# A change to a kernel

A Trainium2 kernel in Tile. Each change is traced through the code before it is run; then its result is given, and at the end why.

## The inputs

From the reference program:

~~~python
D_MODEL = 1024
BATCH = 1
SEQ = 512
DEPTH = 2
GRID_W = 64
CTX_LEN = 256
N_MIXERS = 2
N_ATTN_LAYERS = (DEPTH + N_MIXERS - 1) // N_MIXERS
N_RET_LAYERS = DEPTH // N_MIXERS
HEAD_DIM = 64
N_HEADS = D_MODEL // HEAD_DIM
N_KV_HEADS = N_HEADS // 4
GQA_GROUP = N_HEADS // N_KV_HEADS
WINDOW = 128
ATTN_BLOCK = 128
ATTN_PROJ = (N_HEADS + 2 * N_KV_HEADS) * HEAD_DIM
RET_HEADS = D_MODEL // 256
RET_QK_DIM = D_MODEL // RET_HEADS
RET_V_DIM = 2 * D_MODEL // RET_HEADS
RET_VWIDTH = 2 * D_MODEL
RET_CHUNK = 128
RET_PROJ = 2 * D_MODEL + 2 * RET_VWIDTH
D_FF = -(-8 * D_MODEL // (3 * 256)) * 256
ROPE_BASE = 10000.0
EPS = 1e-6
NEG_INF = -1e30
kernel_name = 'hybrid_swa_sink_retention_dit'
_drawn_inputs = setup_inputs
def setup_inputs(seed: int = 0) -> dict:
    key = jax.random.key(seed)
    ks = jax.random.split(key, 19)
    f32 = jnp.float32
    def nrm(k, shape, scale):
        return jax.random.normal(k, shape, f32) * scale
    gamma = 1.0 - 2.0 ** (-5.0 - np.arange(RET_HEADS))
    decay_init = jnp.asarray(np.log(gamma / (1.0 - gamma)), dtype=f32)
    return {
        'x': nrm(ks[0], (BATCH, SEQ, D_MODEL), 1.0),
        'c': nrm(ks[1], (BATCH, D_MODEL), 1.0),
        'ctx': nrm(ks[2], (BATCH, CTX_LEN, D_MODEL), 1.0),
        'c_ctx': nrm(ks[3], (D_MODEL,), 1.0),
        'ada_w': nrm(ks[4], (DEPTH, D_MODEL, 6 * D_MODEL), 0.5 * D_MODEL ** -0.5),
        'ada_b': nrm(ks[5], (DEPTH, 6 * D_MODEL), 0.02),
        'norm1_g': 1.0 + nrm(ks[6], (DEPTH, D_MODEL), 0.02),
        'norm2_g': 1.0 + nrm(ks[7], (DEPTH, D_MODEL), 0.02),
        'ffn_w_in': nrm(ks[8], (DEPTH, D_MODEL, 2 * D_FF), D_MODEL ** -0.5),
        'ffn_w_out': nrm(ks[9], (DEPTH, D_FF, D_MODEL), D_FF ** -0.5),
        'attn_w_qkv': nrm(ks[10], (N_ATTN_LAYERS, D_MODEL, ATTN_PROJ), D_MODEL ** -0.5),
        'attn_q_norm': 1.0 + nrm(ks[11], (N_ATTN_LAYERS, HEAD_DIM), 0.02),
        'attn_k_norm': 1.0 + nrm(ks[12], (N_ATTN_LAYERS, HEAD_DIM), 0.02),
        'attn_sink': nrm(ks[13], (N_ATTN_LAYERS, N_HEADS), 0.5),
        'attn_w_o': nrm(ks[14], (N_ATTN_LAYERS, N_HEADS * HEAD_DIM, D_MODEL), (N_HEADS * HEAD_DIM) ** -0.5),
        'ret_w_qkvg': nrm(ks[15], (N_RET_LAYERS, D_MODEL, RET_PROJ), D_MODEL ** -0.5),
        'ret_decay_logit': decay_init[None, None, :] + nrm(ks[16], (N_RET_LAYERS, 2, RET_HEADS), 0.01),
        'ret_gn_g': 1.0 + nrm(ks[17], (N_RET_LAYERS, RET_VWIDTH), 0.02),
        'ret_w_o': nrm(ks[18], (N_RET_LAYERS, RET_VWIDTH, D_MODEL), RET_VWIDTH ** -0.5),
    }
def setup_inputs(seed=0):
    import zlib
    import numpy as np
    out = dict(_drawn_inputs(seed))
    spreads = {}
    factors = {'norm1_g': 7.681,
     'norm2_g': 6.412,
     'attn_q_norm': 8.0,
     'attn_k_norm': 8.0,
     'attn_sink': 8.0,
     'ret_gn_g': 8.0}
    for name, (base, spread) in spreads.items():
        noise = np.random.default_rng([zlib.crc32(name.encode()), seed]).standard_normal(out[name].shape)
        drawn = base * np.exp(spread * noise) if base else spread * noise
        out[name] = jnp.asarray(drawn.astype(out[name].dtype))
    for name, factor in factors.items():
        out[name] = (out[name] * factor).astype(out[name].dtype)
    return out
~~~

## The kernel

This version passes the check below. Parts that the changes do not touch are left out, as marked.

~~~python
import math
from contextlib import ExitStack
import concourse.bass as bass
import concourse.tile as tile
from concourse import mybir
from concourse._compat import with_exitstack
F32 = mybir.dt.float32
F32R = mybir.dt.float32r
BF16 = mybir.dt.bfloat16
AF = mybir.ActivationFunctionType
ALU = mybir.AluOpType
P = 128
# ... lines 13 to 15 left out
SC = 256
# ... lines 17 to 42 left out
def dit_kernel(ctx, tc, xT, cT, crow, small, consts, masks, tabs0, tabs1, jtab, adaQ, adaN, adaT, wst, out):
    nc = tc.nc
    mult, add, sub = ALU.mult, ALU.add, ALU.subtract
# ... lines 46 to 50 left out
    rp = ctx.enter_context(tc.tile_pool(name="rp", bufs=1, reuse_waits="tile"))
    psJ = ctx.enter_context(tc.tile_pool(name="psJ", bufs=1, reuse_waits="tile", space=PSUM))
    def T(pool, cols, tag, bufs, dt=F32):
        return pool.tile([P, cols], dt, tag=tag, bufs=bufs, name=tag)
# ... lines 55 to 75 left out
    def after(ins, others):
        for o in others:
            tc.add_manual_dep(ins.ins, o.ins.name, order, reason="table set turn")
    def ln_exp_turn():
        pre = nc.scalar.preload_act_table_set("natural_log_exp_and_others")
        after(pre, turn["silu"])
        turn.update(pre=pre, lnexp=[], silu=[])
    def lnexp(*args, **kw):
        ins = nc.scalar.activation(*args, **kw)
        after(ins, [turn["pre"]])
        turn["lnexp"].append(ins)
        return ins
    def silu(out_, in_):
        ins = nc.scalar.activation(out_, in_, AF.Silu)
        after(ins, turn["silu"][:1] or turn["lnexp"])
        turn["silu"].append(ins)
# ... lines 92 to 102 left out
        bufs = own
# ... lines 104 to 109 left out
    def next_w(pool, own=2, raw=None, behind=(), low=()):
        raw = raw or w_raw()
        hi, lo = w_parts(pool, own)
        after(nc.scalar.copy(hi, raw), behind)
        after(nc.vector.tensor_tensor(lo, raw, hi, op=sub), low)
        return hi, lo
    def mm3(o, w, x, first, last, behind=()):
        whi, wlo = w
        xhi, xlo = x
        after(nc.tensor.matmul(o, whi, xhi, start=first, stop=False), behind)
# ... lines 120 to 124 left out
    def project_pair(ws, hs, os, between=None, at=2):
        for k in range(KT):
            for w, o in zip(ws, os):
                ins = mm3(o, (w[0][:, k * P:(k + 1) * P], w[1][:, k * P:(k + 1) * P]), hs[k], k == 0, k == KT - 1)
            if k == at and between:
                between([ins])
# ... lines 131 to 152 left out
    def neg_half_rstd(y, z, tot, count):
        first = lnexp(y, tot, AF.Ln, scale=1.0 / count, bias=eps)
        lnexp(y, y, AF.Exp, scale=-0.5)
        square = nc.scalar.activation(z, y, AF.Square, scale=0.5 / math.sqrt(count))
        nc.vector.scalar_tensor_tensor(z, tot, count * EPS, z, add, mult)
# ... lines 158 to 160 left out
    def add_square(s, k, t, c=slice(None), eng=nc.vector, tmp=t_sq, fresh=True):
# ... lines 162 to 166 left out
        ins = nc.scalar.activation(sq, t[:, c], AF.Square)
        eng.tensor_tensor(ssq[s][:, c], ssq[s][:, c], sq, op=add)
        return ins
    def rms(s, c=slice(None), bank=pj, behind=()):
        y = ssq[s][:, c]
        n = y.shape[1]
        tot = bank()[:, :n]
        after(nc.tensor.matmul(tot, ones, y, start=True, stop=True), behind)
        return neg_half_rstd(y, t_sq(n), tot, D)
# ... lines 176 to 185 left out
    def modulate(l, s, which, k, res, h, c=slice(None), t=None, behind=()):
# ... lines 187 to 189 left out
        after(nc.vector.scalar_tensor_tensor(t, res[k][:, c], acol[l, s, which][:, k:k + 1], y, mult, mult), behind)
# ... lines 191 to 199 left out
        return h, last
    def gated_add(s, l, part, d, o, res):
        return nc.vector.scalar_tensor_tensor(res[d], o, mods[l, s][:, part, d:d + 1], res[d], mult, add)
    def cond_rows(pool):
        cr = T(pool, 2048, "crow", 1)
        nc.sync.dma_start(cr, crow.broadcast_to([P, 2048]))
        for i in range(2):
            silu(cr[:, i * 1024:(i + 1) * 1024], cr[:, i * 1024:(i + 1) * 1024])
        return cr
    def ada_tile(l, part, d, streams, cr, behind, room, w=None):
        j = part * 8 + d
        if w is None:
            w = T(room, 1024, "adaw", 1 if l else 3)
        (nc.gpsimd if l else nc.sync).dma_start(w, adaT[l, j])
        for s in streams:
            junk = T(rp, 1024, "y0", 1, BF16) if l else T(room, 1024, "junk", 1, BF16)
            after(nc.vector.tensor_tensor_reduce(junk, w, cr[:, s * 1024:(s + 1) * 1024], 1.0,
                                                 sm_t[:, C_ADAB + l * 48 + j:C_ADAB + l * 48 + j + 1], mult, add,
                                                 mods[l, s][:, part, d:d + 1]), behind)
    A = ExitStack()
    psA = A.enter_context(tc.tile_pool(name="psA", bufs=1, reuse_waits="tile", space=PSUM))
    hpool[0] = A.enter_context(tc.tile_pool(name="hA", bufs=1, reuse_waits="tile", side="right"))
    pT = lambda: T(psA, 512, "pT", 2)
    pO = lambda: T(psA, 512, "pO", 1)
    def cond_columns(pool):
        t = T(pool, 256, "ccol", 1).rearrange("p (k c) -> p k c", c=32)
        nc.vector.memset(t, 0.0)
        silu(t[:, :, 0:2], sm_t[:, C_C:C_C + 16].rearrange("p (k s) -> p k s", s=2))
        return t
    ccol = cond_columns(hpool[0])
    ln_exp_turn()
    def unit_load(u):
        w = []
        for kk in range(4):
            w.append(T(st_p, 1024, "adan", 8))
            nc.sync.dma_start(w[kk], adaN[u, kk])
        return [t[:, a * 512:(a + 1) * 512] for t in w for a in range(2)]
    def ada_unit(u, w, bank=pT, ccol=ccol):
        part, d0 = u // 2, u % 2 * 4
        o = bank()[:, 0:P]
        for k in range(KT):
            for j in range(4):
                nc.tensor.matmul(o[32 * j:32 * j + 32, :], ccol[:, k, :], w[k][:, j * P:(j + 1) * P],
                                 start=k == 0, stop=k == KT - 1)
        rows = t_sq(P)
        nc.scalar.copy(rows, o)
        def finish():
            t = bank()[:, 0:P]
            nc.tensor.transpose(t, rows, ident)
            tv = t.rearrange("p (j c) -> p c j", c=32)
            for s in range(2):
                nc.vector.tensor_tensor(mods[0, s][:, part, d0:d0 + 4], tv[:, s, :],
                                        sm_t[:, C_ADAB + 4 * u:C_ADAB + 4 * u + 4], op=add)
        return finish
    def ada_quarter_load(q):
        w = [T(st_p, 1024, "adan", 8) for _ in range(4)]
        for i in (2, 3, 0, 1) if q == 0 else range(4):
            nc.sync.dma_start(w[i], adaQ[q, i // 2, i % 2])
        return w
    def quarter_product(o, w, part, ks):
        for k2 in ks:
            for j in range(4):
                k = 2 * k2 + j // 2
                c0 = (k % 4) * 256 + j % 2 * P
                nc.tensor.matmul(o[32 * j:32 * j + 32, part * P:(part + 1) * P], ccol[:, k, :],
                                 w[2 * part + k // 4][:, c0:c0 + P], start=k2 == 0, stop=k2 == 3)
    def quarter_columns(q, t, s, parts=(0, 1)):
        tv = t.rearrange("p (f h d c) -> p c h f d", f=2, h=2, d=2)
        bias = sm_t[:, C_ADAB:C_ADAB + 16].rearrange("p (f d) -> p f d", f=2)[:, :, 2 * q:2 * q + 2]
        f = slice(parts[0], parts[-1] + 1)
        col = mods[0, s][:, f, 2 * q:2 * q + 2]
        nc.vector.tensor_tensor(col, tv[:, s, 0, f], bias[:, f], op=add)
        nc.vector.tensor_tensor(col, tv[:, s, 1, f], col, op=add)
        if 1 in parts:
            fold_gain(0, s, 0, 2 * q, 2 * q + 2)
    def first_quarter(w, norm, fill):
        o, t = pT()[:, 0:256], pT()[:, 0:256]
        def turn(part, rows):
            nc.tensor.transpose(t[:, part * P:(part + 1) * P], rows, ident)
        quarter_product(o, w, 1, range(4))
# ... lines 280 to 287 stand in the diff
        turn(0, shifts)
        return lambda: quarter_columns(0, t, 0, (0,)), lambda: quarter_columns(0, t, 1)
    def ada_quarter(q, w, fill):
        o = pT()[:, 0:256]
        for part in range(2):
            quarter_product(o, w, part, range(4))
        rows = t_sq(256)
        nc.scalar.copy(rows, o)
        fill()
        t = pT()[:, 0:256]
        for part in range(2):
            nc.tensor.transpose(t[:, part * P:(part + 1) * P], rows[:, part * P:(part + 1) * P], ident)
        quarter_columns(q, t, 0)
        return lambda: quarter_columns(q, t, 1)
    AK = ExitStack()
    akv = AK.enter_context(tc.tile_pool(name="akv", bufs=1, reuse_waits="tile"))
    psS = ExitStack()
    ps_v = psS.enter_context(tc.tile_pool(name="psS", bufs=1, reuse_waits="tile", space=PSUM))
    St = ExitStack()
    st_p = St.enter_context(tc.tile_pool(name="st", bufs=1, reuse_waits="tile"))
    h, raw = [[], []], []
    quarters = [slice(256 * i, 256 * i + 256) for i in range(4)]
    HEAD, BACK = slice(0, 512), slice(512, 1024)
    def key_room():
        return [T(akv, 512, "k", 8) for _ in range(2)]
    def raw_cols(i, c):
        return raw[i][:, c] if i < 2 else raw[i][c.start // 512][:, c.start % 512:c.start % 512 + c.stop - c.start]
    def load_cols(i, c):
        nc.sync.dma_start(raw_cols(i, c), wst[wpos[0] + i][:, c])
    def high(i, c):
        nc.scalar.copy(wkv[i][0][:, c], raw_cols(i, c))
    def low(i, c):
        nc.vector.tensor_tensor(wkv[i][1][:, c], raw_cols(i, c), wkv[i][0][:, c], op=sub)
    res0 = [load_stream(0), None]
    nc.sync.dma_start(cst, consts)
    wq = [ada_quarter_load(0)]
    raw = [T(rp, 1024, "wraw", 2) for _ in range(2)]
    raw += [key_room(), key_room()]
    wkv = [(T(p, 1024, "whi", 2, F32R), T(p, 1024, "wlo", 2, F32R)) for p in (st_p, st_p, rp, rp)]
    load_cols(0, quarters[0])
    load_cols(1, quarters[0])
    load_cols(2, HEAD)
    res0[1] = load_stream(1, 0, 4)
    wq.append(ada_quarter_load(1))
    load_cols(0, quarters[1])
    load_cols(1, quarters[1])
    res0[1] += load_stream(1, 4)
    load_cols(2, BACK)
    load_cols(0, BACK)
    load_cols(1, BACK)
    wq.append(ada_quarter_load(2))
    load_cols(3, HEAD)
    load_cols(3, BACK)
    wq.append(ada_quarter_load(3))
    wpos[0] += 4
    rope0 = T(akv, 1024, "rope0", 1)
    nc.sync.dma_start(rope0.rearrange("p (a n) -> p a n", a=2), tabs0)
    mask = T(akv, NM * P, "mask", 1, BF16)
    mtmp = [t_hn(min(4, NM - i) * P) for i in range(0, NM, 4)]
    for i, mt in enumerate(mtmp):
        nc.sync.dma_start(mt, masks[:, 4 * i * P:4 * i * P + mt.shape[1]])
    q_raw = [key_room()]
    for i, c in enumerate((HEAD, BACK)):
        nc.sync.dma_start(q_raw[0][i], wst[wpos[0]][:, c])
    wpos[0] += 1
    wu = [unit_load(u) for u in UNITS[:2]]
    q_raw.append(w_raw())
    wu += [unit_load(u) for u in UNITS[2:]]
    kvx = [pj(), pj()]
    kvc = pO()
    kvv = [T(ps_v, 512, "kvv", 3) for _ in range(3)]
    def busy(n, k=0):
        nc.tensor.matmul(kvv[2][:, :n], ones, res0[0][k][:, :n], start=True, stop=True)
    def squares0(s, *ks):
        for k in ks:
            add_square(s, k, res0[s][k], tmp=(t_sq, lambda n: T(st_p, SC, "sc", 2)[:, :n])[s])
    def hidden0(s, *ks, between=(), early=()):
        y, ts = ssq[s], []
        for k in ks:
            if s == 1 and k == 0:
                off_grid(hpool[0], 48)
            h[s].append(h_tiles(s))
            if s == 1 and k == 0:
                off_grid(hpool[0], 16)
            ts.append(T(st_p, 512, "hs", 3)[:, :NTOK[s]])
            nc.vector.scalar_tensor_tensor(ts[-1], res0[s][k], acol[0, s, 0][:, k:k + 1], y, mult, mult)
            for b in early if k == ks[0] else ():
                b()
            nc.scalar.activation(h[s][k][0], ts[-1], AF.Identity, bias=mods[0, s][:, 0, k:k + 1])
        for b in between:
            b()
        for k, t in zip(ks, ts):
            nc.vector.scalar_tensor_tensor(h[s][k][1], t, mods[0, s][:, 0, k:k + 1], h[s][k][0], add, sub)
    def keys(s, q):
        steps = [(j, a, b) for j in range(2) for a, b in ((0, 0), (1, 0), (0, 1))]
        if s == 0:
            steps = [steps[i] for i in (0, 1, 3, 4, 2, 5)]
        for j, a, b in steps:
            o = kvx[j] if s == 0 else kvc[:, j * SC:(j + 1) * SC]
            for k in (2 * q, 2 * q + 1):
                last = nc.tensor.matmul(o, wkv[j][a][:, k * P:(k + 1) * P], h[s][k][b],
                                        start=k + a + b == 0 and (s == 0 or j == 0),
                                        stop=k == KT - 1 and b == 1, skip_group_check=s == 1)
        return last
    def values(s, q, tiles=None):
        first = None
        for t in tiles or ((0, 1, 2, 3), (4, 5))[s]:
            tok = slice((t - 4 * s) * P, (t - 4 * s) * P + P)
            o = kvv[t // 2][:, t % 2 * 256:t % 2 * 256 + 256]
            for k in (2 * q, 2 * q + 1):
                cs = slice((k % 4) * 256, (k % 4) * 256 + 256)
                (whi, wlo), (hi, lo) = wkv[2 + q // 2], h[s][k]
                for i, (a, b) in enumerate(((hi, whi), (hi, wlo), (lo, whi))):
                    ins = nc.tensor.matmul(o, a[:, tok], b[:, cs], start=k + i == 0 and t % 2 == 0,
                                           stop=k == KT - 1 and i == 2, skip_group_check=True)
                    first = first or ins
        return first
    def cut(w):
        return [tuple(t[:, k * P:(k + 1) * P] for t in w) for k in range(KT)]
    def key_room_w(raw=None, behind=()):
        if raw is None:
            raw = w_raw()
            raw = raw[:, 0:512], raw[:, 512:1024]
        hi, lo = [], []
        for c in range(2):
            hi.append(T(akv, 512, "k", 8, F32R))
            lo.append(T(akv, 512, "k", 8, F32R))
            after(nc.scalar.copy(hi[c], raw[c]), behind)
            nc.vector.tensor_tensor(lo[c], raw[c], hi[c], op=sub)
        return [(hi[k // 4][:, k % 4 * P:k % 4 * P + P], lo[k // 4][:, k % 4 * P:k % 4 * P + P]) for k in range(KT)]
    with tc.manual_schedule(engines={mybir.EngineType.PE, mybir.EngineType.DVE, mybir.EngineType.Activation}):
        squares0(0, *range(KT - 1))
        last_square = t_sq(SX)
# ... lines 421 to 427 stand in the diff
            high(0, quarters[0])
            high(1, quarters[0])
            busy(SC)
        c0, c1 = first_quarter(wq[0], lambda: neg_half_rstd(ssq[0], t_sq(SX), tot, D), first_fill)
        busy(SX)
        hidden0(0, 0, 1, between=(lambda: low(0, quarters[0]), lambda: low(1, quarters[0])), early=(c0,))
        high(2, HEAD)
        c1()
        keys(0, 0)
        low(2, HEAD)
        squares0(1, 0, 1, 2, 3)
        values(0, 0, (0,))
        c1 = ada_quarter(1, wq[1], lambda: values(0, 0, (1,)))
        high(0, quarters[1])
        high(1, quarters[1])
        values(0, 0, (2, 3))
        hidden0(0, 2, 3, between=(lambda: low(0, quarters[1]), lambda: low(1, quarters[1])))
        c1()
        high(2, BACK)
        low(2, BACK)
        squares0(1, 4, 5, 6, 7)
        high(0, BACK)
        high(1, BACK)
        low(0, quarters[2])
        low(1, quarters[2])
        keys(0, 1)
        values(0, 1, (0, 1))
        c1 = ada_quarter(2, wq[2], lambda: values(0, 1, (2,)))
        hidden0(0, 4, 5)
        rms(1, bank=pT)
        values(0, 1, (3,))
        high(3, HEAD)
        low(3, HEAD)
        c1()
        keys(0, 2)
        hidden0(1, 0, 1)
        low(0, quarters[3])
        low(1, quarters[3])
        c1 = ada_quarter(3, wq[3], lambda: values(0, 2, (0,)))
        c1()
        hidden0(0, 6, 7)
        values(0, 2, (1, 2, 3))
        keys(1, 0)
        hidden0(1, 2, 3)
        high(3, BACK)
        end = ada_unit(UNITS[0], wu[0])
        keys(0, 3)
        end()
        hidden0(1, 4, 5)
        keys(1, 1)
        end = ada_unit(UNITS[1], wu[1])
        hidden0(1, 6, 7)
        low(3, BACK)
        keys(1, 2)
        end()
        last_key = keys(1, 3)
        q0_w = key_room_w(q_raw[0])
        for i, mt in enumerate(mtmp):
            nc.vector.tensor_copy(mask[:, 4 * i * P:4 * i * P + mt.shape[1]], mt)
    swap16 = [i + 16 if i < 16 else i - 16 for i in range(32)]
    kx, kc = {}, {}
    room = lambda: T(rp, 512, "res", 12)
    kn, ksq = ([room() for _ in range(3)] for _ in range(2))
    for a, b, o in zip(kn, ksq, (kvx[0], kvc, kvx[1])):
        nc.scalar.activation(b, o, AF.Square)
        nc.scalar.activation(a, o, AF.Identity, scale=qk_gain[:, 1:2])
    def rope_key(t):
        yy = room()
        nc.vector.stream_shuffle(yy, t, swap16)
        nc.vector.tensor_tensor(t, t, rope0[:, 0:512], op=mult)
        nc.vector.tensor_tensor(yy, yy, rope0[:, 512:1024], op=mult)
        nc.vector.tensor_tensor(t, t, yy, op=add)
    def key_factor(i, bank=pj):
        tot = bank()
        nc.tensor.matmul(tot, bd, ksq[i], start=True, stop=True)
        y = room()
        last = neg_half_rstd(y, ksq[i], tot, HD)
        nc.vector.tensor_tensor(kn[i], kn[i], y, op=mult)
        return last
    def key_parts(e, src, tag="k", bufs=8):
# ... lines 508 to 515 left out
    with tc.manual_schedule(engines={mybir.EngineType.PE}):
        after(values(0, 3), [last_key])
# ... lines 518 to 538 left out
        for t in range(6):
            v = T(akv, 256, "v", 6)
            nc.scalar.copy(v, kvv[t // 2][:, t % 2 * 256:t % 2 * 256 + 256])
# ... lines 542 to 546 left out
    def make_q(j, w=None, raw=None, behind=()):
# ... lines 548 to 578 left out
        def norms():
            tot = pj(12)
            for s, sq in enumerate(sqs):
                for b in range(NTOK[s] // P):
                    c = 8 * s + 2 * b
                    nc.tensor.matmul(tot[:, c:c + 2], sq[:, b * P:(b + 1) * P], bd[:, 0:P:64], start=True, stop=True)
            y, u, z = qs[:, 0], qs[:, 1], qs[:, 2]
            neg_half_rstd(y, z, tot, HD)
            nc.vector.scalar_tensor_tensor(u, tot, HD * EPS, y, add, mult)
# ... lines 588 to 598 left out
        def third():
            part(1, 3, KT)
            shape(1)
        return [first, second, third, norms]
# ... lines 603 to 612 left out
    class Block:
# ... lines 614 to 658 left out
        def turn(self, kis, heads, eng, behind=()):
            tp = pT()
            for i, (ki, hd) in enumerate((ki, hd) for ki in kis for hd in heads):
                ins = nc.tensor.transpose(tp[:, i * P:(i + 1) * P], self.pr[hd][:, ki * P:(ki + 1) * P], ident)
                if i == 0:
                    after(ins, behind)
# ... lines 665 to 679 left out
        def products(self, O, first, behind):
            for ki, t in enumerate(self.keys):
                vg = vt[t][:, self.g * HD:(self.g + 1) * HD]
                for e in range(2):
                    ins = nc.tensor.matmul(O[64 * e:64 * e + 64, :], vg, self.moving(ki, e), start=first and ki == 0,
                                           stop=ki == len(self.keys) - 1, skip_group_check=True)
                    if behind and ki == 0:
                        tc.add_manual_dep(ins.ins, behind.ins.name, run_dep, reason="value products in one run")
    def output(one, two):
        g, s, half = one.g, one.s, one.b // 2
        O = pO()
# ... lines 691 to 721 left out
    after(nc.scalar.activation(t1, dec, AF.Abs), [last_key])
# ... lines 723 to 744 left out
    def last_room_w():
        raw, lo = w_raw(), T(akv, 1024, "rope0", 1, F32R)
        hi = [T(akv, 512, "k", 8, F32R) for _ in range(2)]
        for c in range(2):
            cs = slice(512 * c, 512 * c + 512)
            after(nc.scalar.copy(hi[c], raw[:, cs]), copied[-1:])
            nc.vector.tensor_tensor(lo[:, cs], raw[:, cs], hi[c], op=sub)
        return [(hi[k // 4][:, k % 4 * P:k % 4 * P + P], lo[:, k * P:k * P + P]) for k in range(KT)]
    def out_part(s, d, k0, k1, bank=pj):
# ... lines 754 to 759 left out
        ins = gated_add(s, 0, 2, d, begun[s, d], streams[s][1])
        add_square(s, d, streams[s][1][d])
        return ins
# ... lines 763 to 769 left out
    def unit_half():
        u, c, w = halves.pop()
        part, o = u // 2, pT()[:, 0:P]
# ... lines 773 to 778 left out
        def finish():
            t = pT()[:, 0:P]
# ... lines 781 to 834 left out
    for s, d in WO_ORDER:
        out_part(s, d, 0, KT)
        if (s, d) == (1, 4):
            ln_exp_turn()
            scaled = rms(0, bank=pT)[1]
    A.close()
    def product(o, a, b, c0, first):
        for k in range(4):
            ws = slice(c0 + k * P, c0 + (k + 1) * P)
            (whi, wlo), (xhi, xlo) = (t[:, ws] for t in b), a(k)
            for i, (p, r) in enumerate(((whi, xhi), (wlo, xhi), (whi, xlo))):
                ins = nc.tensor.matmul(o, p, r, start=first and k + i == 0, stop=k == 3 and i == 2,
                                       skip_group_check=not first)
        return ins
# ... lines 849 to 878 left out
    def context_shape(behind):
        rms(1, behind=behind)
        for k in range(KT):
            for s, c in ((0, slice(0, SX)), (1, slice(SX, WIDE))):
# ... lines 883 to 886 left out
                after(nc.scalar.activation(t, t, AF.Identity, bias=mods[0, s][:, 3, k:k + 1]), shaped[min(k + 2, KT - 1)][:1])
# ... lines 888 to 928 left out
    def first_two(w, w1):
        a, ts = new_act(), []
        for i in range(2):
            X, Y = bank("X"), bank("Y")
# ... lines 933 to 936 left out
            if i == 0:
                ts.append(gate_half(w1[0], 0))
                w1.append(spare_w(context_scaled[3:4], context_scaled[3:4]))
        return a, plain(w1, ts)
# ... lines 941 to 947 left out
    def seven():
# ... lines 949 to 964 left out
        X, Y, Z = bank("X"), bank("Y"), bank("Z")
# ... lines 966 to 968 left out
        after(rounded[0], [nc.scalar.copy(c11, Y)])
# ... lines 970 to 986 left out
    def spare_w(behind=(), low=()):
        raw, w = w_raw(), (T(fp, 1024, "wraw", 1, F32R), T(fp, 1024, "adaw", 1, F32R))
        after(nc.scalar.copy(w[0], raw), behind)
        after(nc.vector.tensor_tensor(w[1], raw, w[0], op=sub), low)
        return w
    def token_room_w():
        raw, w = raw_turn(), ([], [])
        for c in range(2):
            hi, lo = (T(ep, 768, "aq", 8, F32R)[:, 0:512] for _ in range(2))
            src = raw[:, 512 * c:512 * c + 512]
            after(nc.scalar.copy(hi, src), copies[:1])
# ... lines 998 to 1009 left out
    def output(acts):
        nd = 1024 // (len(acts) * P)
        w = []
        for d in range(KT):
            if len(w) * nd <= d:
                w.append(next_w(fp, 1, raw_turn()))
            for s, res, c in streams:
                o = bank("Z")[:, 0:SC] if s else pj()
                out_products(o, w[d // nd], d % nd * P, acts, c, nd * P)
                ins = gated_add(s, 0, 5, d, o, res)
                if cr and s == 0 and d % 2:
                    ada_next(ins)
# ... lines 1022 to 1104 left out
    R = ExitStack()
    hS = H.enter_context(tc.tile_pool(name="hS", bufs=1, reuse_waits="tile", side="right"))
    psR = R.enter_context(tc.tile_pool(name="psR", bufs=1, reuse_waits="tile", space=PSUM))
    qw = R.enter_context(tc.tile_pool(name="qw", bufs=1, reuse_waits="tile"))
# ... lines 1109 to 1115 left out
    def chunk(i, own=False):
        raw = T(qw, 1024, "wx", 4) if own else T(rp, 1024, "wraw", 2)
        nc.sync.dma_start(raw, wst[i])
        return raw
    def split_chunk(raw, behind=(), low=()):
        hi, lo = w_parts(qp)
        after(nc.scalar.copy(hi, raw), behind)
        last_split[0] = nc.vector.tensor_tensor(lo, raw, hi, op=sub)
        after(last_split[0], low)
        return hi, lo
# ... lines 1126 to 1134 left out
    def token_sums(hm, part, sh2, sums, behind=()):
# ... lines 1136 to 1138 left out
        for k in range(4):
            t1, t2 = hm[k], hm[k + 4]
            after(nc.vector.scalar_tensor_tensor(t2[:, q2], t1[:, q2], sh2[:, k:k + 1], t2[:, q2], add, add), behind)
# ... lines 1142 to 1151 left out
    quarter_of = operands(first_quarters, h_sum)
    def latent_norm(ks, half, behind=()):
        b, y, c = mods[1, 0], ssq[0], HALVES[half]
        for k in ks:
# ... lines 1156 to 1158 left out
            after(nc.vector.scalar_tensor_tensor(t, xr[k][:, c], acol[1, 0, 0][:, k:k + 1], y[:, c], mult, mult), behind)
# ... lines 1160 to 1171 left out
    def product_q(o, a, w, first):
        for k in range(4):
            xhi, xlo = a(k)
            for e in range(2):
                ws = slice(k * 256 + e * P, k * 256 + e * P + P)
                for i, (p, r) in enumerate(((w[0], xhi), (w[1], xhi), (w[0], xlo))):
                    ins = nc.tensor.matmul(o[:, e * SC:(e + 1) * SC], p[:, ws], r, start=first and k + e + i == 0,
                                           stop=k == 3 and i == 2, skip_group_check=True)
        return ins
    def product_v(os, a, w, first, tiles=(0, 1)):
        for t in tiles:
            o = os[t]
            tok = slice(t * P, t * P + P)
            for k in range(4):
                whi, wlo = (p[:, k % 2 * 512:k % 2 * 512 + 512] for p in w[k // 2])
                xhi, xlo = (x[:, tok] for x in a(k))
                for i, (p, r) in enumerate(((xhi, whi), (xhi, wlo), (xlo, whi))):
                    ins = nc.tensor.matmul(o, p, r, start=first and k + i == 0, stop=k == 3 and i == 2,
                                           skip_group_check=not first)
        return ins
# ... lines 1192 to 1202 left out
    def strips(hd, behind=(), pieces=None):
# ... lines 1204 to 1207 left out
        dx, dcx, dt_ = T(qa, 896, "dx", 1), T(qa, 640, "dcx", 1), t_hn(256)
        after(lnexp(dx[:, 512:896], jt[:, 128:512], AF.Exp, scale=lf), behind)
        lnexp(dx[:, 0:384], jt[:, 0:384], AF.Exp, scale=nlb, bias=dcol[:, 2, hd:hd + 1])
        lnexp(dt_[:, 0:128], jt[:, 640:768], AF.Exp, scale=lf)
        lnexp(dt_[:, 128:256], jt[:, 768:896], AF.Exp, scale=lb)
        nc.vector.tensor_tensor(dt_, dt_, jt[:, 896:1152], op=mult)
        nc.vector.tensor_tensor(dx[:, 384:512], dt_[:, 0:128], dt_[:, 128:256], op=add)
        lnexp(dcx, jt[:, 0:640], AF.Exp, scale=lf, bias=dcol[:, 0, hd:hd + 1])
        for c in (slice(0, 320), slice(320, 640)):
            e = (t_hn if pieces is None else t_sq)(320)
            lnexp(e, jt[:, c], AF.Exp, scale=nlb, bias=dcol[:, 1, hd:hd + 1])
            if pieces is None:
                nc.vector.tensor_tensor(dcx[:, c], dcx[:, c], e, op=add)
            else:
                pieces.append((dcx[:, c], e))
        return dx, dcx
    def rope_tables():
        t = T(qp, 1152, "rj", 1)[:, 0:1024]
        nc.sync.dma_start(t.rearrange("p (a n) -> p a n", a=2), tabs1)
        return t[:, 0:512], t[:, 512:1024]
    def first_weights_v(hd):
        return [split_chunk(chunk(chunk_base + 16 * hd + 4 + i)) for i in range(2)]
    def values_first(w):
        Y = [W4("Z"), W4("Z")]
        ins = product_v(Y, quarter_of("11"), w, True, (0,))
        product_v(Y, quarter_of("11"), w, True, (1,))
        vt = [T(rp, 512, "res", 12) for _ in range(4)]
        for t in range(2):
            nc.scalar.copy(vt[t], Y[t])
        return w, Y, vt, ins
    def context_values(w):
        c = [pj(), pj()]
        product_v(c, context_half(0), w, True)
        return c
    latent_norm(range(4), 0)
    b11 = first_weights_v(0)
    latent_norm(range(4, KT), 0, [last_split[0]])
    normed = context_norm()
    b11, Yv, vt, ins = values_first(b11)
    rms(0, HALVES[1], bank=pj, behind=[ins])
    for hd in range(RH):
        bq = chunk_base + 16 * hd
        bv, bg = bq + 4, bq + 8
        def other_values():
            b21 = [split_chunk(chunk(bv + i)) for i in (2, 3)]
            Xv = [W4("X"), W4("X")]
            product_v(Xv, quarter_of("12"), b21, True)
            for t in range(2):
                nc.vector.tensor_tensor(vt[t], vt[t], Xv[t], op=add)
            c = cv if hd else context_values(b11)
            product_v(c, context_half(1), b21, False)
            vt.extend((T(rp, 512, "y0", 1), T(qp, 512, "vc", 1)))
            for t in range(2):
                nc.scalar.copy(vt[4 + t], c[t])
        if hd == 0:
            other_values()
        k11, k21 = split_chunk(chunk(bq)), split_chunk(chunk(bq + 1))
        if hd == 0:
            latent_norm(range(KT), 1)
            sums = token_sums(hm, 0, T(qp, 64, "sh2", 1), h_sum, [normed])
            pieces = []
            dx, dcx = strips(0, [sums], pieces)
        cos1, sin1 = rope_tables()
        Y, X, kc = W4("Y"), W4("X"), W4("X")
        kt, qt = [[T(qa, 512, "gate", 4) for _ in range(2)] for _ in range(2)]
        halves = lambda o: enumerate((o[:, 0:SC], o[:, SC:2 * SC]))
        product_q(Y, quarter_of("11"), k11, True)
        for e, o in halves(Y):
            nc.scalar.copy(kt[e][:, HALVES[0]], o)
        product_q(X, quarter_of("12"), k21, True)
        for e, o in halves(X):
            nc.vector.tensor_tensor(kt[e][:, HALVES[0]], kt[e][:, HALVES[0]], o, op=add)
        product_q(kc, context_half(0), k11, True)
        product_q(kc, context_half(1), k21, False)
        kch = []
        for e, o in halves(kc):
            kk = T(qp, 512, "rkc", 2, F32R)
            split(o, kk[:, 0:SC], kk[:, SC:])
            kch.append((kk[:, 0:SC], kk[:, SC:]))
        q12, q22, k11, k21 = chunk(bq + 2, True), chunk(bq + 3, True), chunk(bq), chunk(bq + 1, True)
# ... lines 1288 to 1296 stand in the diff
        Y2 = W4("Y")
        product_q(Y, quarter_of(2), w2, False)
        for e, o in halves(Y):
            turned_q = nc.scalar.copy(qt[e][:, HALVES[0]], o)
        w4 = split_chunk(k21, [] if hd else [turned_q])
        if not hd:
            for t, e in pieces:
                after(nc.vector.tensor_tensor(t, t, e, op=add), last_split)
        product_q(Y2, quarter_of(1), w1, True)
        for e, o in halves(Y2):
            nc.scalar.copy(qt[e][:, HALVES[1]], o)
        product_q(Y, quarter_of(3), w3, False)
        for e, o in halves(Y):
            nc.vector.tensor_tensor(qt[e][:, HALVES[1]], qt[e][:, HALVES[1]], o, op=add)
        product_q(Y2, quarter_of(4), w22, False)
        for e, o in halves(Y2):
            nc.vector.tensor_tensor(qt[e][:, HALVES[0]], qt[e][:, HALVES[0]], o, op=add)
        product_q(Y, quarter_of("22"), w4, False)
        for e, o in halves(Y):
            nc.scalar.copy(kt[e][:, HALVES[1]], o)
        qh = rope_pair(qt, cos1, sin1)
        if hd:
            other_values()
        g12, w2, w4 = [], [], []
        v11 = []
        for i in range(2):
            g12.append(chunk(bg + i, True))
            g22 = chunk(bg + 2 + i)
            v11.append(chunk(bv + i, True))
            after(nc.vector.tensor_tensor(g12[i], g22, g12[i], op=sub), [] if hd else first_sum)
            nc.vector.tensor_tensor(v11[i], g12[i], v11[i], op=add)
            w2.append(split_chunk(v11[i]))
        parted = last_split[:]
        w3 = [split_chunk(g) for g in g12]
        for i in range(2):
            v21 = chunk(bv + 2 + i)
            after(nc.vector.tensor_tensor(v21, v21, v11[i], op=sub), parted)
            w4.append(split_chunk(v21))
        gate = [T(qa, 512, "gate", 4) for _ in range(4)]
        if hd:
            kh = rope_pair(kt, cos1, sin1)
        else:
            gate[2:4], vt[2:4] = vt[2:4], gate[2:4]
# ... lines 1340 to 1346 stand in the diff
            product_v(Yv, quarter_of("22"), w4, False, (t,))
            nc.scalar.copy(vt[2 + t], Yv[t])
        last_values(0)
        ov = [W4("X"), W4("X"), W4("Y"), W4("Y")]
        decayed = []
        def scores(m):
            s = 0 if m < 4 else 1
            mm = m - 4 * s
            tok = slice(mm * P, mm * P + P)
            v = T(qw, 1024, "wx", 4, F32R)
            split(vt[m], v[:, 0:512], v[:, 512:])
            so = pj()
            kk = turned_k[0] if s == 0 else kch
# ... lines 1360 to 1366 stand in the diff
            dec_ap = dx[:, 384 - 128 * mm:896 - 128 * mm] if s == 0 else dcx[:, 128 - 128 * mm:640 - 128 * mm]
            nc.vector.scalar_tensor_tensor(sd, so, 1.0 / 16.0, dec_ap, mult, mult)
            ss = T(qw, 1024, "wx", 4, F32R)
            decayed.append(split(sd, ss[:, 0:512], ss[:, 512:]))
            return (v[:, 0:512], v[:, 512:]), (ss[:, 0:512], ss[:, 512:])
        def accumulate(i, v, sc):
            for n in range(4):
                ns = slice(n * P, n * P + P)
                nc.tensor.matmul(ov[n], sc[0][:, ns], v[0], start=i == 0, stop=False)
                nc.tensor.matmul(ov[n], sc[0][:, ns], v[1], start=False, stop=False)
                nc.tensor.matmul(ov[n], sc[1][:, ns], v[0], start=False, stop=i == 5)
        chunks = (0, 1, 2, 3, 4, 5) if hd else (4, 5, 0, 1, 2, 3)
        turned_k = [kh if hd else None]
        pend = scores(chunks[0])
        if not hd:
            turned_k[0] = rope_pair(kt, cos1, sin1)
        last_values(1)
        for i in range(1, 6):
            cur = scores(chunks[i])
            accumulate(i - 1, *pend)
            pend = cur
        accumulate(5, *pend)
        w1 = []
        for i in range(2):
            g, v = chunk(bg + i), chunk(bv + i)
            after(nc.vector.tensor_tensor(g, g, v, op=sub), decayed[1:1 + i])
            w1.append(split_chunk(g))
        w22 = [split_chunk(chunk(bg + 2 + i), decayed[2 + i:3 + i]) for i in range(2)]
        Zg = [W4("Z"), W4("Z")]
        last = hd == RH - 1
        product_v(Zg, quarter_of(1), w1, True)
        for t in range(2):
            nc.vector.tensor_tensor(gate[2 + t], gate[2 + t], Zg[t], op=add)
        product_v(Zg, quarter_of(4), w22, False, (0,))
        if hd:
            ln_exp_turn()
        small_t = T(rp, 256, "y1", 1)
        mv = small_t[:, 0:64]
        mean, var = mv[:, 0:8:2], mv[:, 1:8:2]
        r, z = mv[:, 8:12], mv[:, 12:16]
        for n in range(4):
            bst = small_t[:, 64 + 16 * n:70 + 16 * n]
            nc.vector.bn_stats(bst, ov[n])
            nc.vector.bn_aggr(mv[:, 2 * n:2 * n + 2], bst)
        lnexp(r, var, AF.Ln, bias=eps)
        lnexp(r, r, AF.Exp, scale=-0.5)
        nc.vector.tensor_tensor(z, r, r, op=mult)
        nc.vector.scalar_tensor_tensor(z, var, EPS, z, add, mult)
        nc.vector.tensor_scalar(z, z, -0.5, 1.5, op0=mult, op1=add)
        nc.vector.tensor_tensor(r, r, z, op=mult)
        for n in (2, 3, 0, 1):
            nc.vector.tensor_scalar(ov[n], ov[n], mv[:, 2 * n:2 * n + 1], r[:, n:n + 1], op0=sub, op1=mult)
        if not last:
            dx, dcx = strips(hd + 1)
        def gated(n):
            silu(gate[n], gate[n])
            return nc.vector.tensor_tensor(gate[n], ov[n], gate[n], op=mult)
        tps = []
        yt = [(t_qk(), t_qk()) for _ in range(4)]
        def transposes(i):
            if last:
                a, b = W4("XY"[i]), W4("XY"[i])
                tps[:] = [t[:, c] for t in (a, b) for c in HALVES]
            elif not tps:
                tps.extend((W4("X"), W4("X"), W4("Y"), W4("Y")))
            for n in (2 * i, 2 * i + 1):
                c0 = (n - 2 * i if last else n) * P
                for e in range(4):
                    nc.tensor.transpose(tps[e][:, c0:c0 + P], gate[n][:, e * P:(e + 1) * P], ident)
        def turned(c):
            for e, (hi, lo) in enumerate(yt):
                gn = sm_t[:, C_GN + hd * 4 + e:C_GN + hd * 4 + e + 1]
                t = tps[e] if last else tps[e][:, c]
                high = nc.scalar.activation(hi[:, c], t, AF.Identity, scale=gn)
                low = nc.vector.scalar_tensor_tensor(lo[:, c], t, gn, hi[:, c], mult, sub)
            return high, low
        gated(2)
        gated(3)
        if last:
            transposes(1)
            rows = turned(HALVES[1])
        product_v(Zg, quarter_of(4), w22, False, (1,))
        for t in range(2):
            after(nc.vector.tensor_tensor(gate[t], gate[t], Zg[t], op=add), rows[1:1 + t] if last else ())
            last_gate = gated(t)
        if not last:
            b11, Yv, vt, ins = values_first(first_weights_v(hd + 1))
# ... lines 1454 to 1477 left out
        def first_weights(room, behind=(), low=()):
# ... lines 1479 to 1481 left out
            after(nc.scalar.copy(hi, raw), behind)
            after(nc.vector.tensor_tensor(lo, raw, hi, op=sub), low)
        wx_parts = lambda: (T(qw, 1024, "wx", 4, F32R), T(qw, 1024, "wx", 4, F32R))
# ... lines 1485 to 1493 left out
        for i, c in ((0, HALVES[1]), (1, HALVES[0])):
            for d in range(KT):
                ins = out_tile(d, c, "XY" if i else "jZ")
# ... lines 1497 to 1504 left out
                if i == 1 and d > 1:
                    done.append(second_norm(d - 2, HALVES[1], [ins]))
                if i == 1 and d > 3:
                    after(ins, done[d - 4:d - 3])
# ... lines 1509 to 1551 left out
    def seven(added, behind=()):
# ... lines 1553 to 1556 left out
        after(nc.scalar.copy(b11[0], g), behind)
        after(nc.vector.tensor_tensor(b11[1], g, b11[0], op=sub), behind)
        split(u[:, 512:1024], *b22)
        quarter_sums(g, u)
        after(split(u, *b32), added[0:1])
        after(split(g, *b14), added[1:2])
        X, Y, Z = (T(psF, 512, n, 2)[:, 0:SC] for n in "XYZ")
# ... lines 1564 to 1655 left out
    for hd in range(RH):
# ... lines 1657 to 1726 left out
def kernel(**inputs):
# ... lines 1728 to 1733 left out
    for name, a in arrs.items():
        arrays[f"in_{name}_dram"] = a
        args.append(nc.dram_tensor(f"in_{name}_dram", a.shape, mybir.dt.from_np(a.dtype),
                                   kind="ExternalInput").ap())
    args.append(nc.dram_tensor("out_0_dram", (P, KT, SX), F32, kind="ExternalOutput").ap())
# ... lines 1739 to 1743 left out
~~~

## The check

Each version is built for the chip and then run in the instruction-level simulator with its race detector on. The run must end, and the outputs must be finite and agree with the reference within bounds. A version can fail by a data race, a semaphore race, a deadlock, NaN or inf, wrong values, a read of memory that it has not written, or a refusal by the build. The simulator fills memory that was never written with NaN and refuses most reads of bytes that still belong to an earlier tile. Tile gives a tile its slot at its first write; tiles of one tag take their slots in the order in which the code first writes them, while other ready work may be reordered; a deadlock over slots is found when the kernel is built.

## Change 1, to the kernel above

~~~diff
--- before.py
+++ after.py
@@ -280,8 +280,8 @@
         scales, shifts = (T(st_p, SC, "sc", 2)[:, :P] for _ in range(2))
         nc.vector.tensor_copy(scales, o[:, P:])
         turn(1, scales)
+        quarter_columns(0, t, 0, (1,))
         norm()
-        quarter_columns(0, t, 0, (1,))
         quarter_product(o, w, 0, range(4))
         nc.scalar.copy(shifts, o[:, 0:P])
         fill()
@@ -421,7 +421,7 @@
         nc.scalar.activation(last_square, res0[0][KT - 1], AF.Square)
         for k in range(4):
             busy(SX, k)
-        tot = pT()
+        tot = kvv[1]
         nc.tensor.matmul(tot, ones, last_square, start=True, stop=False)
         nc.tensor.matmul(tot, ones, ssq[0], start=False, stop=True)
         def first_fill():
@@ -1288,9 +1288,15 @@
         nc.vector.tensor_tensor(q12, q22, q12, op=sub)
         nc.vector.tensor_tensor(k11, q12, k11, op=add)
         w2 = split_chunk(k11)
-        nc.vector.tensor_tensor(k21, k21, k11, op=sub)
-        nc.vector.tensor_tensor(k11, q22, k11, op=sub)
-        w1 = split_chunk(k11)
+        if hd:
+            nc.vector.tensor_tensor(k21, k21, k11, op=sub)
+            nc.vector.tensor_tensor(k11, q22, k11, op=sub)
+            w1 = split_chunk(k11)
+        else:
+            k22 = T(qw, 1024, "wx", 4)
+            ins = nc.vector.tensor_tensor(k22, q22, k11, op=sub)
+            after(nc.vector.tensor_tensor(k21, k21, k11, op=sub), [ins])
+            w1 = split_chunk(k22)
         first_sum = last_split[:]
         sums_end = [] if hd else first_sum
         w3, w22 = split_chunk(q12, sums_end, sums_end), split_chunk(q22, sums_end, sums_end)
@@ -1340,7 +1346,7 @@
         product_v(Yv, quarter_of(2), w2, False)
         for t in range(2):
             nc.scalar.copy(gate[t], Yv[t])
-        product_v(Yv, quarter_of(3), w3, False)
+        third = product_v(Yv, quarter_of(3), w3, False)
         for t in range(2):
             nc.scalar.copy(gate[2 + t], Yv[t])
         def last_values(t):
@@ -1360,7 +1366,7 @@
             for i in range(2):
                 khi, klo = kk[i]
                 qhi, qlo = qh[i]
-                nc.tensor.matmul(so, khi[:, tok], qhi, start=i == 0, stop=False)
+                after(nc.tensor.matmul(so, khi[:, tok], qhi, start=i == 0, stop=False), [third])
                 nc.tensor.matmul(so, khi[:, tok], qlo, start=False, stop=False)
                 nc.tensor.matmul(so, klo[:, tok], qhi, start=False, stop=i == 1)
             sd = t_hn(SX)
~~~

### Trace

1. The hunks, in order.
- Hunk 1, `first_quarter`: `quarter_columns(0, t, 0, (1,))` moves ahead of `norm()`. It touches `t` (tag `pT`), `mods[0, 0]` and `fold_gain`.
- Hunk 2: `tot` becomes `kvv[1]` (pool `psS`, tag `kvv`, 3 slots) instead of a `pT` tile.
- Hunk 3: for `hd == 0`, a new tile `k22` (pool `qw`, tag `wx`, 4 slots) takes `q22 - k11`, and an order edge puts the `k21` update behind it. Other heads are unchanged.
- Hunk 4: the last matmul of the `w3` product is named `third`.
- Hunk 5: both `khi x qhi` matmuls of each `scores` call get an order edge to `third`.

2. Hunk 1, data. Does the moved block need anything that `norm()` makes? It reads `tv[:, 0, ...]` for part 1, written by `turn(1, scales)` just above, plus the bias in `sm_t`, and writes `mods[0, 0][:, 1:2, 0:2]`. Then `fold_gain(0, 0, 0, 0, 2)` runs; its body is left out. For stream 1, though, `c1()` calls the same `fold_gain` before `rms(1, bank=pT)`, so its form does not need a normalised `ssq`. On the printed lines, `norm()` makes only `ssq[0]` and a `t_sq` tile. The consumers, `hidden0(0, 0, 1)`, come after both. Closed.

3. Hunk 1, engine order. PE, DVE and Activation follow code order here.
- DVE: copy `scales`, the part 1 column adds and fold, then the `scalar_tensor_tensor` of `norm`.
- PE: the `tot` matmuls, product part 1, `turn(1)`, product part 0, `turn(0)`.

The column adds wait for `turn(1)`, which waits for the `scales` copy and for a slot for `t`. With the old `tot = pT()`, the tiles `tot`, `o`, `t` shared two slots. `t` would then wait for the release of `tot`, which needs the DVE step of `norm`, now queued behind an instruction that waits for `t`. That would be a cycle, so the question is whether hunk 2 removes it.

4. Hunk 2, slots. `tot` no longer has tag `pT`. No earlier printed instruction writes a `pT` tile, since `ada_unit` runs later. So `o` and `t` take the two slots and `turn(1)` waits for `scales`, not for the release of a slot. The suspected cycle of step 3 does not form. The later sequence `o`, `t`, `o'`, `t'` keeps each tile waiting for the one two before it: `o'` for `scalar.copy(shifts, ...)`, and `t'` for the first `c1()`, which is called before `ada_quarter(1, ...)`. Both precede in program order.

5. Hunk 2, shape and first use. `kvv[1]` is 512 FP32 columns, 2 KiB, one bank, as a `pT` tile is. The product `ones x last_square` writes all `SX` columns with `start=True`, the second adds `ssq[0]` with `stop=True`. `kvv[2]` belongs to `busy`, so `busy(SC)` does not touch the sum. First writes come in the order `kvv[2]`, `kvv[1]`, `kvv[0]`; three tiles on three slots need no release.

6. Hunk 2, reuse of the bank. Can the values be added onto the old sum of squares? The first later writer is `values(0, 0, (2, 3))`.
- Tile 2, `k=0, i=0`: `start=True` on columns 0:256. The Trainium skill's page on PSUM says that such a matmul clears the written bits of the whole 2 KiB bank over the quadrants written; here that is 128 partitions, so all four.
- Tile 2, the rest: accumulates.
- Tile 3, `k=0, i=0`: `start=False` on columns 256:512; the bits are clear, so it overwrites; later ones add.

PE program order is fixed in this block and matmuls land in issue order, so tile 3 cannot precede the clearing. In quarters 1 to 3, `start` is false throughout. The old sum does not survive.

7. Hunk 2, readers of `tot`. `norm()` reads it in the `Ln` on Activation and in `scalar_tensor_tensor` on DVE, both called before `values(0, 0, (2, 3))`. The write-after-read is on one tile, so Tile orders it. The two readers are chained: the DVE op takes `z`, made by `Square` after `Ln`. No two engines are on that bank at once. The DVE op has one PSUM input, `tot`, and `z` in SBUF.

8. Hunk 3, arithmetic. Old: `k21 -= k11`, then `k11 = q22 - k11`, split as `w1`. New: `k22 = q22 - k11`, `k21 -= k11`, split `k22`. `k11` is not changed between the two, and `q22` is still the raw chunk, so both values match. `k22` is wholly written (1024 columns, FP32, SBUF) before `split_chunk(k22)` reads it. `first_sum` still takes the split of `w1`. The edge to `ins` runs forward on DVE.

9. Hunk 3, slots of `wx`. In the printed lines `q12`, `q22`, `k21` hold three slots, and `k22` takes the fourth. Next come `g12[0]`, `v11[0]`, `g12[1]`, `v11[1]`. Previously `g12[0]` had the free slot; now it waits for a release. Is that release behind a `g12` load? `k22` is freed by the `w1` split, `q12` by the `w3` split, `q22` by `w22`, `k21` by `w4`. The first needs a pair from `w_parts(qp)`, in the same order as before; `w3` and `w22` wait for `first_sum`; `w4` waits for `turned_q`, which needs `product_q(Y, quarter_of(2), w2, False)`. None reads a `g` or `v11` chunk, so four releases serve four loads. The `wraw` slot of `k11` now frees after the `k21` update instead of after the `w1` split. The tag keeps 4 slots of the same size, so space does not grow.

10. Hunks 4 and 5, edges. `third` is the returned `ins` of `product_v`, a PE matmul issued before any `scores` call in the same head; the closure reads this head's value. Every edge points backward in code. The risk is an ancestor of `third` waiting for a slot that only work after `scores` frees.
- `third` overwrites `Yv`, so it waits for the copies into `gate[0]` and `gate[1]`. The four `gate` slots are held by `kt` and `qt`.
- For `hd == 0`, `rope_pair(kt, ...)` stands after `scores(4)`, so the `kt` slots free late. But `qh = rope_pair(qt, ...)` stands earlier and frees two slots, enough for `gate[0:2]`.
- After the swap, `gate[2:4]` are old `res` tiles and `vt[2:4]` are the two fresh gate tiles, first written in `last_values(0)` and `last_values(1)`. Those copies may wait for `kt`, but `third` precedes them and does not depend on them.

11. The other ancestors of `third`: `w2` and `w3`, split from `v11` and `g12`, whose slots step 9 released. `scores` takes `wx` tiles only after these, and `so = pj()` shares no tag with `Yv`. For `hd > 0`, `kh = rope_pair(kt, ...)` comes before the gates are filled, so all four slots free ahead of `third`. The first `scores(4)` reads `kch` and `vt[4]`, made earlier. No cycle.

12. Weighing. No fault stands. The riskiest new access is `tot = kvv[1]` with the moved column read. It is closed by `start=k + i == 0 and t % 2 == 0` in `values` and by the two free `pT` slots. Next is the edge on `third`, closed by the earlier `rope_pair(qt, cos1, sin1)`. Doubt remains over the bodies left out: `fold_gain`, `w_parts`, `rope_pair`. The forecast is that the version passes.

Verdict before the run: it passes the check (chance of passing: 88 in 100).

### Result

The version passed the check. It also gave the right result on a Trainium2 chip.

## Why change 1 passed

A near version deadlocked:

~~~text
DeadlockException: Deadlock detected!
Tile pT_275 (needed by I-295, InstMatmult from kernel.py::278) is waiting for a slot of tag 'pT' (without tag= or offset=, a tile's tag is its name) of pool 'psA' (bufs=2); all of that tag's slots are held by pT_271, pT_274.
Tile adan_176 (needed by I-180, InstDMACopy from kernel.py::257) is waiting for a slot of tag 'adan' (without tag= or offset=, a tile's tag is its name) of pool 'st' (bufs=8); all of that tag's slots are held by adan_128, adan_129, adan_157, adan_158, adan_159, adan_160, adan_174, adan_175.
[cut]
~~~

From that version to this one:

~~~diff
--- before.py
+++ after.py
@@ -422,5 +422,5 @@
         for k in range(4):
             busy(SX, k)
-        tot = pT()
+        tot = kvv[1]
         nc.tensor.matmul(tot, ones, last_square, start=True, stop=False)
         nc.tensor.matmul(tot, ones, ssq[0], start=False, stop=True)
~~~

The fragile place is the moved `quarter_columns(0, t, 0, (1,))`, now ahead of `norm()` inside a block whose `tc.manual_schedule` lists DVE, so by the code DVE keeps written order. That read needs `t`, the second `pT()` tile in `first_quarter`, and `pT` has two slots.

What keeps it right is `tot = kvv[1]`. The sum of squares then holds no `pT` slot, so `o` and `t` fit.

The near version differs only there, with `tot = pT()`. Its message says that pT_275 waits while pT_271 and pT_274 hold both slots; from the code these are likely `t`, `tot` and `o`. `tot` is freed only after the `scalar_tensor_tensor` in `norm`, which DVE reaches after the column read that waits for `t`. `o` is freed only after its part 0 product and the copy into `shifts`, and that product follows `turn(1, scales)` on PE. The adan_176 line is likely downstream; the rest of the message is cut.

The borrowed bank is safe because `values` starts tile 2 with `start=k + i == 0 and t % 2 == 0`. By the Trainium skill's PSUM page this clears the written bits of the whole bank on the quadrants written, so tile 3 overwrites the old sum.

The trace in hindsight. The forecast was right. Steps 3 and 4 decided it: step 3 described the cycle that the near version's message shows, and step 4 named the freed `pT` slot.

Step 10 is false in "`third` overwrites `Yv`": `product_v(Yv, quarter_of(3), w3, False)` never sets `start`, so it adds onto `Yv`. The wait on the earlier copies remains. Step 11's "The first `scores(4)`" fits only `hd == 0`; for later heads `chunks` begins with 0, so `scores(0)` reads `kh` and `vt[0]`.

Steps 2, 9, 10 and 11 rested partly on left-out lines: `fold_gain`, `w_parts`, `rope_pair`, `pj`, `W4`. The pass settles those doubts for slots and values in this build; the correct chip result agrees.

To carry over. When a read of a PSUM tile moves ahead of another tile's release in a block whose engine order is fixed, count the live tiles of that tag against `bufs`. If a tile is moved to another bank to make room, check that the bank's next accumulation begins with a start that clears it.
